# A change to a kernel

A Trainium2 kernel in Tile for eight cores. Each change is traced through the code before it is run; then its result is given, and at the end why.

## The inputs

From the reference program:

~~~python
D_MODEL = 1024
BATCH = 1
SEQ = 512
DEPTH = 1
MLA_HEADS = 8
MLA_NOPE_DIM = 64
MLA_ROPE_DIM = 32
MLA_V_DIM = 64
MLA_Q_RANK = 256
MLA_KV_RANK = 128
MOBA_HEADS = 8
MOBA_HEAD_DIM = 64
MOBA_BLOCK = 256
MOBA_TOPK = 3
MOBA_Q_CHUNK = 32
D_FF = 4 * D_MODEL
ROPE_THETA = 10000.0
NORM_EPS = 1e-6
Q_BLOCK = 128
NEG_INF = -1e30
MLA_WIDTH = MLA_HEADS * MLA_V_DIM
MOBA_WIDTH = MOBA_HEADS * MOBA_HEAD_DIM
MIX_WIDTH = MLA_WIDTH + MOBA_WIDTH
IN_COLS = MLA_Q_RANK + MLA_KV_RANK + MLA_ROPE_DIM + 3 * MOBA_WIDTH
kernel_name = 'hymba_mla_moba_sandwich_layer'
_drawn_inputs = setup_float32
def setup_float32(seed: int = 0) -> dict:
    key = jax.random.key(0)
    ks = jax.random.split(key, 14)
    def nrm(k, shape, scale):
        return jax.random.normal(k, shape, jnp.float32) * scale
    def gain(k, n):
        return 1.0 + 0.05 * jax.random.normal(k, (DEPTH, n), jnp.float32)
    return {
        'x': nrm(ks[0], (BATCH, SEQ, D_MODEL), 1.0),
        'attn_pre_g': gain(ks[1], D_MODEL),
        'w_in': nrm(ks[2], (DEPTH, D_MODEL, IN_COLS), D_MODEL ** -0.5),
        'mla_q_norm_g': gain(ks[3], MLA_Q_RANK),
        'w_mla_q_up': nrm(ks[4], (DEPTH, MLA_Q_RANK, MLA_HEADS * (MLA_NOPE_DIM + MLA_ROPE_DIM)), MLA_Q_RANK ** -0.5),
        'mla_kv_norm_g': gain(ks[5], MLA_KV_RANK),
        'w_mla_kv_up': nrm(ks[6], (DEPTH, MLA_KV_RANK, MLA_HEADS * (MLA_NOPE_DIM + MLA_V_DIM)), MLA_KV_RANK ** -0.5),
        'w_out': nrm(ks[7], (DEPTH, MIX_WIDTH, D_MODEL), MIX_WIDTH ** -0.5),
        'attn_post_g': gain(ks[8], D_MODEL),
        'mlp_pre_g': gain(ks[9], D_MODEL),
        'w_up': nrm(ks[10], (DEPTH, D_MODEL, D_FF), D_MODEL ** -0.5),
        'w_down': nrm(ks[11], (DEPTH, D_FF, D_MODEL), D_FF ** -0.5),
        'mlp_post_g': gain(ks[12], D_MODEL),
    }
def setup_float32(seed=0):
    import zlib
    import numpy as np
    out = dict(_drawn_inputs(seed))
    spreads = {}
    factors = {}
    for name, (base, spread) in spreads.items():
        noise = np.random.default_rng([zlib.crc32(name.encode()), seed]).standard_normal(out[name].shape)
        drawn = base * np.exp(spread * noise) if base else spread * noise
        out[name] = __import__('jax').numpy.asarray(drawn.astype(out[name].dtype))
    for name, factor in factors.items():
        out[name] = (out[name] * factor).astype(out[name].dtype)
    return out
def setup_inputs():
    return {k: jnp.asarray(v).astype(jnp.bfloat16) for k, v in setup_float32(0).items()}
~~~

## The kernel

This version passes the check below. Parts that the changes do not touch are left out, as marked.

~~~python
import math
import ml_dtypes
import numpy as np
import concourse.bass as bass
from concourse import mybir
BF = mybir.dt.bfloat16
F32 = mybir.dt.float32
ACT = mybir.ActivationFunctionType
ALU = mybir.AluOpType
AX = mybir.AxisListType
GROUPS = [list(range(8))]
EPS = 1e-6
S, D = 512, 1024
def input_shard_spec():
    eight = ("core_a", "core_b", "hbm")
    return {
        "x": (None, eight, None),
        "w_mla_q_up": (None, None, eight),
        "w_mla_kv_up": (None, None, eight),
        "w_up": (None, None, eight),
        "w_down": (None, eight, None),
    }
def _tables():
    bf = ml_dtypes.bfloat16
    pos = np.arange(S, dtype=np.float32)
    def angles(half):
        inv = (1.0 / (np.float32(10000.0) ** (np.arange(half, dtype=np.float32) / np.float32(half)))).astype(np.float32)
        return pos[:, None] * inv[None, :]
    a64 = angles(32)
    a32 = angles(16)
    cs = np.concatenate([np.cos(a64).T, np.sin(a64).T], axis=1)
    tabm = np.concatenate([np.cos(a32)[:, np.arange(32) % 16].T, np.sin(a32)[:, np.arange(32) % 16].T], axis=0).astype(bf)
    sel = np.zeros((128, 64), np.float32)
    for k in range(128):
        for e in range(2):
            sel[k, 32 * e + 16 * e + k % 16] = 1.0
    pa = np.arange(128)
    pair = ((pa[:, None] % 32 == pa[None, :] % 32) / 1024.0).astype(np.float32)
    hsel = np.zeros((4, 128), np.float32)
    hsel[pa // 32, pa] = 1.0
    hrows = np.zeros((128, 128), np.float32)
    hrows[0:4] = hsel
    tabs = np.concatenate([sel, hrows, pair], axis=1).astype(bf)
    kr = np.zeros((8, 64, 64), np.float32)
    for r in range(8):
        for t in range(64):
            tok = 64 * r + t
            c, s = np.cos(a32[tok]), np.sin(a32[tok])
            kr[r, t] = np.concatenate([c, c, -s, s])
    return cs.astype(bf), tabs, tabm, kr
def kernel(tc, ins, outs):
    nc = tc.nc
    PE, DVE, SC, GP, SP = nc.tensor, nc.vector, nc.scalar, nc.gpsimd, nc.sync
    ET = mybir.EngineType
# ... lines 55 to 59 left out
    def low():
        return nc.allow_low_precision(reason="sums of 256 squares, accumulated in fp32, rounded once as matmul operands")
    def after(inst, earlier):
        tc.add_manual_dep(
            inst.ins,
            earlier.ins.name,
            mybir.DependencyInfo(mybir.DependencyClass.Sync, mybir.DependencyReason.DATA),
            reason="keep the DMA engines free for the exchange",
        )
    with tc.sbuf_pool(name="sb", bufs=1) as sb, tc.psum_pool(name="ps", bufs=7) as ps, tc.psum_pool(
        name="pw", bufs=1
    ) as pw:
        def T(name, shape, dt=BF):
            return sb.tile(shape, dt, name=name)
        def bank(dt=F32):
            return ps.tile([128, 1024 if dt == BF else 512], dt, name="bank", tag="bank")
        uTo = T("uTo", [128, 8, 64])
        uTg = [T(f"uTg{i}", [128, 4, 512]) for i in range(2)]
        cTo = T("cTo", [128, 4, 64])
        cTg = [T("cTg0", [128, 8, 2, 64]), T("cTg1", [128, 512])]
        kT = [T(f"kT{h}", [128, 512]) for h in range(2)]
        mixT = T("mixT", [128, 8, 64])
        mixR = T("mixR", [128, 8, 64])
        u2To = T("u2To", [128, 2, 2, 4, 32])
        u2Tg = [T(f"u2Tg{i}", [128, 8, (2, 2, 4, 4, 4)[i], 32]) for i in range(5)]
        yP = [T(f"yP{i}", [128, 1024]) for i in range(4)]
        yR = [T(f"yR{i}", [128, 1024]) for i in range(4)]
        oB = [T(f"oB{i}", [128, 256]) for i in range(3)]
        oG = [T(f"oG{i}", [(32, 16, 16)[i], 8, 1024]) for i in range(3)]
        shared = [uTg[0], uTg[1], *cTg, kT[0], mixR, *u2Tg, *yR, *oG]
        wt = T("wt", [128, 512])
        wps = pw.tile([128, 512], F32, name="wps")
        def warm(n, cols=512):
            for _ in range(n):
                PE.matmul(wps[:, 0:cols], wt[:, 0:128], wt[:, 0:cols], start=True, stop=True)
        with (
            tc.collective(replica_groups=GROUPS, shared_outs=[t[:] for t in shared], sems=30) as cc,
            tc.manual_schedule(engines={ET.PE, ET.SP, ET.Pool}),
        ):
            sems = iter(cc.sems)
            def exchange(dst, src, **pattern):
                sem = next(sems)
                inc = cc.remote_dma_broadcast_einops(dst, src, remote_sem=sem, **pattern)
                trigger = cc.last_trigger
                cc.wait_inc(sem, inc, acquire=[dst])
                return trigger
# ... lines 106 to 111 left out
            g8 = T("g8", [8, 128])
            SP.dma_start(out=g8[:], in_=ins["attn_pre_g"][0].rearrange("(k p) -> k p", p=128))
            SP.dma_start(out=wlat[:, 4:8], in_=w_in[:, 4:8, 0:416])
            SC.preload_act_table_set("natural_log_exp_and_others")
            ones = T("ones", [128, 128])
            DVE.memset(ones[:], 1.0)
            zeros = T("zeros", [128, 128])
            DVE.memset(zeros[:], 0.0)
            def select(dst, src, pattern, base, step, op, fill):
                GP.affine_select(
                    out=dst, in_=src, pattern=pattern, compare_op=op, fill=fill, base=base, channel_multiplier=step
                )
            ident_t = T("ident", [128, 128])
            ident = ident_t[:]
            select(ident, ones[:], [[-1, 128]], 0, 1, ALU.is_equal, 0.0)
            pid_gp = GP.partition_id()
            krt = T("krt", [64, 64], F32)
            GP.dma_start(out=krt[:], in_=kr_d[bass.ds(pid_gp, 1), :, :])
            rot_t = T("rot", [128, 128])
            rotm = rot_t[:]
            rot4 = rotm.rearrange("p (b h i) -> p b h i", b=2, h=2)
            zero4 = zeros[:].rearrange("p (b h i) -> p b h i", b=2, h=2)
            select(rot4[:, :, 0], zero4[:, :, 0], [[-64, 2], [-1, 32]], -32, 1, ALU.not_equal, -1.0)
            select(rot4[:, :, 1], zero4[:, :, 1], [[-64, 2], [-1, 32]], 0, 1, ALU.not_equal, 1.0)
            pid = SP.partition_id()
            gl = T("gl", [4, 128])
            DVE.memset(gl[:], 1.0)
# ... lines 139 to 160 left out
            def rsq(name, ms, lo=0, hi=128, power=-0.5, bias=None):
                ln = sb.tile([128, 1], F32, name=f"ln_{name}")
                SC.activation(ln[lo:hi], ms, ACT.Ln, bias=epst[lo:hi] if bias is None else bias)
                r = sb.tile([128, 1], F32, name=f"r_{name}")
                SC.activation(r[lo:hi], ln[lo:hi], ACT.Exp, scale=power)
                return r
# ... lines 167 to 180 left out
            for i in range(2):
# ... lines 182 to 186 left out
                sent_u = DVE.tensor_tensor(
                    uTo[:, 4 * i : 4 * i + 4],
                    tp[:, 0:256].rearrange("p (k t) -> p k t", k=4),
                    gT0[:, 4 * i : 4 * i + 4].unsqueeze(2).broadcast_to([128, 4, 64]),
                    ALU.mult,
                )
                exchange(
                    uTg[i][:].rearrange("p k (r t) -> p k r t", r=8), uTo[:, 4 * i : 4 * i + 4], repeat="R p k t -> S p k R t"
                )
            mask_n_t = T("mask_n", [128, 128])
            mask_n = mask_n_t[:]
            select(mask_n, zeros[:], [[-1, 128]], 0, 1, ALU.is_ge, -1e30)
            GP.memset(kT[1][64:65, :], 0.0)
            GP.memset(qT[1][64:65, :], 0.0)
            for h in range(2):
                GP.memset(va[h][:, :, 64:65], 1.0)
            wqu = T("wqu", [128, 2, 128])
            first = SP.dma_start(out=wqu[:, :, 0:96], in_=ins["w_mla_q_up"][0].rearrange("(k p) c -> p k c", p=128))
            after(first, sent_u)
            wkvu = T("wkvu", [128, 128])
            SP.dma_start(out=wkvu[:], in_=ins["w_mla_kv_up"][0])
            tabs = T("tabs", [128, 320])
            SP.dma_start(out=wv[:, 0:3], in_=w_in[:, 0:3, bass.ds(pid * 64 + 1440, 64)])
            sel = [tabs[:, 0:32], tabs[:, 32:64]]
            hsel, pair = tabs[0:4, 64:192], tabs[:, 192:320]
            gpost = T("gpost", [4, 768])
            SP.dma_start(out=gpost[:, 0:256], in_=ins["attn_post_g"][0].rearrange("(c f) -> c f", c=4))
            SP.dma_start(out=gpost[:, 256:512], in_=ins["mlp_pre_g"][0].rearrange("(c f) -> c f", c=4))
            SP.dma_start(out=gpost[:, 512:768], in_=ins["mlp_post_g"][0].rearrange("(c f) -> c f", c=4))
            lps, lps2 = bank(), bank()
            for i in range(2):
                for k in range(4 * i, 4 * i + 4):
# ... lines 219 to 251 left out
            qps = bank()
            def project_qk(lo, hi):
                for k in range(lo, hi):
                    PE.matmul(qps[:], wqk[:, k, :], uTg[k // 4][:, k % 4, :], start=k == 0, stop=k == 7)
# ... lines 256 to 277 left out
            t2 = T("t2", [128, 512])
            tabm = T("tabm", [128, 512])
            after(SP.dma_start(out=tabm[64:128, :], in_=tabm_d[:, :]), sent_c)
            SP.dma_start(out=wv[:, 3:8], in_=w_in[:, 3:8, bass.ds(pid * 64 + 1440, 64)])
            SP.dma_start(out=tabs[:], in_=tabs_d[:, :])
            wo = T("wo", [128, 8, 1024])
            wo_d = ins["w_out"][0].rearrange("(t r p) d -> t p r d", t=2, p=64)
            for i in range(2):
                for t in range(2):
                    SP.dma_start(out=wo[64 * t : 64 * t + 64, 4 * i : 4 * i + 4], in_=wo_d[t, :, 4 * i : 4 * i + 4])
                if i == 0:
                    xo = T("xo", [128, 2, 256])
                    for c in range(4):
                        SP.dma_start(
                            out=xo[32 * c : 32 * c + 32], in_=ins["x"][0].rearrange("(e t) (c f) -> c t e f", e=2, c=4)[c]
                        )
            wup = T("wup", [128, 8, 512])
            wdn = T("wdn", [128, 4, 1024])
            wup_d = ins["w_up"][0].rearrange("(k p) c -> p k c", p=128)
            wdn_d = ins["w_down"][0].rearrange("(k p) c -> p k c", p=128)
            SP.dma_start(out=wup[:, 0:4], in_=wup_d[:, 0:4])
            after(GP.tensor_scalar(wqu[:, :, 96:112], wqu[:, :, 80:96], -1.0, None, ALU.mult), sent_c)
            after(GP.tensor_copy(wqu[:, :, 112:128], wqu[:, :, 64:80]), sent_c)
            class Head:
                def __init__(self, h):
                    self.h = h
                    self.rows = (128, 65)[h]
                    self.nm = T(f"nm{h}", [128, 4], F32)
                    self.rec = T(f"rec{h}", [128, 4], F32)
                    self.dm = T(f"dm{h}", [128, 4, 128])
                    self.pT = {}
                    self.o, self.p, self.where, self.whereT = {}, {}, {}, {}
                def scores(self, tiles):
                    h, n_, b, off = self.h, self.rows, bank(), 0
                    for i in tiles:
                        n = 128 * (i + 1)
                        s_ = self.where[i] = b[:, off : off + n]
                        PE.matmul(s_, qT[h][0:n_, n - 128 : n], kT[h][0:n_, 0:n], start=True, stop=False)
                        PE.matmul(s_[:, n - 128 : n], ident, mask_n, start=False, stop=True)
                        off += n
                def scoresT(self, tiles):
                    h, n_, b, off = self.h, self.rows, bank(), 0
                    for i in tiles:
                        q = slice(128 * i, 128 * i + 128)
                        s_ = self.whereT[i] = b[:, off : off + 128 * (i + 1)].rearrange("p (j q) -> p j q", q=128)
                        for j in range(i + 1):
                            PE.matmul(
                                s_[:, j], kT[h][0:n_, 128 * j : 128 * j + 128], qT[h][0:n_, q], start=off == j == 0, stop=False
                            )
                        PE.matmul(s_[:, i], mask_n, ident, start=False, stop=False)
                        off += 128 * (i + 1)
                def maximum(self, i):
                    DVE.tensor_reduce(self.nm[:, i : i + 1], self.where[i], AX.X, ALU.max, negate=True)
                def diagonal(self, i):
                    DVE.tensor_scalar(self.dm[:, i], ident, self.nm[:, i : i + 1], None, ALU.mult)
                def probsT(self, i):
                    rhs = self.dm[:, i].unsqueeze(1).broadcast_to([128, i + 1, 128])
                    PE.matmul(self.whereT[i], ones[:], rhs, start=False, stop=True)
                    self.pT[i] = T(f"pT{i}", [128, i + 1, 128])
                    SC.activation(self.pT[i][:], self.whereT[i], ACT.Exp)
                def probs(self, i):
                    p = self.p[i] = T(f"p{self.h}{i}", [128, i + 1, 128])
                    SC.activation(
                        p[:], self.where[i].rearrange("p (j k) -> p j k", k=128), ACT.Exp, bias=self.nm[:, i : i + 1]
                    )
                def transpose(self, lo, hi):
                    b, off = bank(BF), 0
                    for i in range(lo, hi):
                        for j in range(i + 1):
                            PE.transpose(b[:, off : off + 128], self.p[i][:, j], ident)
                            off += 128
                    t, off = T(f"pTt{lo}", [128, off]), 0
                    for i in range(lo, hi):
                        self.pT[i] = t[:, off : off + 128 * (i + 1)].rearrange("p (j q) -> p j q", q=128)
                        off += 128 * (i + 1)
                    return t[:], b[:, 0:off]
                def values(self, lo, hi):
                    b = bank()
                    for i in range(lo, hi):
                        for j in range(i + 1):
                            PE.matmul(
                                b[:, 65 * (i - lo) : 65 * (i - lo) + 65], self.pT[i][:, j], va[self.h][:, j, :], start=j == 0, stop=j == i
                            )
                    self.o[lo] = b[:, 0 : 65 * (hi - lo)].rearrange("p (i d) -> p i d", d=65)
                def normalise(self, lo, hi):
                    h = self.h
                    DVE.reciprocal(self.rec[:, lo:hi].unsqueeze(2), self.o[lo][:, :, 64:65])
                    DVE.tensor_tensor(
                        on[:, lo:hi, 64 * h : 64 * h + 64],
                        self.o[lo][:, :, 0:64],
                        self.rec[:, lo:hi].unsqueeze(2).broadcast_to([128, hi - lo, 64]),
                        ALU.mult,
                    )
            on = T("on", [128, 4, 128])
            def mix(lo, hi):
                b = bank(BF)
                for i in range(lo, hi):
                    PE.transpose(b[:, 128 * (i - lo) : 128 * (i - lo) + 128], on[:, i, :], ident)
                return mixT[:, 2 * lo : 2 * hi, :], b[:, 0 : 128 * (hi - lo)].rearrange("p (s t) -> p s t", t=64)
            def evac(pair):
                return SC.activation(*pair, ACT.Copy)
            moba, mla = Head(1), Head(0)
            def project_v(ks):
                for k in ks:
                    for r in range(4):
                        PE.matmul(
                            vps[:, 64 * r : 64 * r + 64],
                            uTg[k // 4][:, k % 4, 128 * r : 128 * r + 128],
                            wv[:, k, :],
                            start=k == r == 0,
                            stop=k == 7 and r == 3,
                        )
            with tc.manual_schedule(engines={ET.DVE, ET.Activation}):
                SC.activation(qraw[:], qps[:], ACT.Copy)
                DVE.tensor_tensor(t1[:], qraw[:], cosq[:], ALU.mult)
                GP.tensor_tensor(t2[:, 256:512], qraw[:, 256:512], sinq[:, 256:512], ALU.mult)
                DVE.tensor_tensor(t2[:, 0:256], qraw[:, 0:256], sinq[:, 0:256], ALU.mult)
                mq, mk, mv, rps, vps = bank(), bank(), bank(), bank(), bank()
                for k in range(2):
                    PE.matmul(mq[:], wqu[:, k, :], cTg[0][:, :, k, :], start=k == 0, stop=k == 1)
                PE.matmul(mk[0:64, :], wkvu[:, 0:64], cTg[1][:], start=True, stop=True)
                SC.activation(qT[0][:], mq[:], ACT.Copy, scale=scale[0])
                SC.activation(kT[0][0:64, :], mk[0:64, :], ACT.Copy)
                DVE.tensor_tensor(qT[0][64:128, :], qT[0][64:128, :], tabm[64:128, :], ALU.mult)
                for r in range(4):
                    PE.matmul(
                        mv[:, 64 * r : 64 * r + 64],
                        cTg[1][:, 128 * r : 128 * r + 128],
                        wkvu[:, 64:128],
                        start=r == 0,
                        stop=r == 3,
                    )
                DVE.tensor_copy(va[0][:, :, 0:64], mv[:, 0:256].rearrange("p (q d) -> p q d", q=4))
                project_v(range(3))
                PE.matmul(rps[:], ident, t1[:], start=True, stop=False)
                PE.matmul(rps[:], rotm, t2[:], start=False, stop=True)
                mla.scores((1,))
                mla.scores((3,))
                mla.scores((2, 0))
                SC.activation(qT[1][0:64, :], rps[0:64, :], ACT.Copy, scale=scale[1])
                SC.activation(kT[1][0:64, :], rps[64:128, :], ACT.Copy)
                project_v(range(3, 8))
                for tiles in ((1,), (3,), (2, 0)):
                    for i in tiles:
                        mla.maximum(i)
                    for i in tiles:
                        mla.probs(i)
                moba.scores((3,))
                moba.scores((2,))
                moba.scores((1, 0))
                moba.maximum(3)
                moba.maximum(2)
                moba.diagonal(3)
                moba.maximum(1)
                moba.diagonal(2)
                moba.maximum(0)
                moba.diagonal(1)
                moba.diagonal(0)
                DVE.tensor_copy(va[1][:, :, 0:64], vps[:, 0:256].rearrange("p (q d) -> p q d", q=4))
                moba.scoresT((3,))
                moba.scoresT((2,))
                evac(mla.transpose(3, 4))
                evac(mla.transpose(0, 3))
                moba.probsT(3)
                moba.scoresT((1,))
                moba.scoresT((0,))
                moba.probsT(2)
                moba.probsT(1)
                moba.probsT(0)
                mla.values(0, 4)
                mla.normalise(0, 4)
                moba.values(1, 4)
                moba.normalise(1, 4)
                moba.values(0, 1)
                moba.normalise(0, 1)
                evac(mix(1, 4))
                sent_m = DVE.tensor_copy(*mix(0, 1))
            exchange(mixR[:], mixT[:], rearrange="R p S t -> S p R t")
            g_rows = T("g_rows", [128, 768])
            for i, n in ((0, 512), (512, 256)):
                gps = bank()
                PE.matmul(gps[:, 0:n], hsel, gpost[:, i : i + n], start=True, stop=True)
                after(SC.activation(g_rows[:, i : i + n], gps[:, 0:n], ACT.Copy), sent_m)
            gg = T("gg", [128, 256])
            GP.tensor_tensor(gg[:], g_rows[:, 0:256], g_rows[:, 256:512], ALU.mult)
            xg = T("xg", [128, 2, 256])
            for e in range(2):
                GP.tensor_tensor(xg[:, e], xo[:, e], g_rows[:, 256:512], ALU.mult)
            after(SP.dma_start(out=wup[:, 4:8], in_=wup_d[:, 4:8]), sent_m)
            SP.dma_start(out=wdn[:, 0:2], in_=wdn_d[:, 0:2])
            warm(5)
            ss1 = T("ss1", [128, 2])
            ss2 = T("ss2", [128, 2])
            r2 = T("r2", [128, 2], F32)
# ... lines 472 to 474 left out
            def project_out(e, between=None):
                yps = bank()
                for r in range(8):
                    for c in range(4):
                        PE.matmul(
                            yps[32 * c : 32 * c + 32, 0:256],
                            mixR[:, r, 32 * e : 32 * e + 32],
                            wo[:, r, 256 * c : 256 * c + 256],
                            start=r == 0,
                            stop=r == 7,
# ... lines 485 to 494 left out
            def norm(e):
                mps = bank()
                PE.matmul(mps[:, 0:1], pair, ss1[:, e : e + 1], start=True, stop=True)
                r1[e] = rsq(f"1{e}", mps[:, 0:1])
            def residual(e, between):
                r = r1[e]
                for j in range(2):
# ... lines 502 to 515 left out
                    else:
                        exchange(u2Tg[2 * e + j + 1][:], u2To[:, e, j], repeat="R p c t -> S p R c t")
                    if j == 0:
                        between()
                after(DVE.tensor_tensor(tp1[:, e], ty[e][:, 0:256], g_rows[:, 0:256], ALU.mult), evac)
                if e == 0:
                    after(SP.dma_start(out=wdn[:, 2:4], in_=wdn_d[:, 2:4]), evac)
                after(DVE.scalar_tensor_tensor(h1[:, e], tp1[:, e], r[:], xo[:, e], ALU.mult, ALU.add), evac)
                with low():
                    SC.activation(junk[:, 0:256], h1[:, e], ACT.Square, accum_out=ss2[:, e : e + 1])
# ... lines 526 to 531 left out
            def u2(e, j, c):
                return u2Tg[c // 2][:, :, c % 2, :] if e == j == 0 else u2Tg[2 * e + j + 1][:, :, c, :]
            def up(e, f, z, js, cs=range(4), between=None):
                for j in js:
                    if j == 1 and between is not None:
                        between()
                    for c in cs:
                        PE.matmul(
                            z[:, 0:256],
                            wup[:, 2 * c + j, 128 * f : 128 * f + 128],
                            u2(e, j, c).rearrange("p r (i a) -> p i r a", i=2),
                            start=j == c == 0,
                            stop=j == 1 and c == 3,
                        )
            def relu2(e, f, z):
                relu = T(f"relu{e}{f}", [128, 256], F32)
                SC.activation(relu[:], z[:, 0:256], ACT.Relu)
                DVE.scalar_tensor_tensor(aT[:, f, e], z[:, 0:256], 0.0, relu[:], ALU.max, ALU.mult)
            def down(q, h, between=None):
                c = slice(512 * h, 512 * h + 512)
                def tokens(f):
                    return aT[:, f, q // 2, 128 * (q % 2) : 128 * (q % 2) + 128]
# ... lines 554 to 580 left out
            class Last:
                def __init__(self, n, e, quarters):
                    self.n, self.e, self.quarters = n, e, quarters
                def reduce(self, i):
                    if i == self.quarters[0]:
                        self.ps = bank()
                    for c in range(4):
                        PE.matmul(
                            self.ps[32 * c : 32 * c + 32, 0:256],
                            sel[i],
                            yR[2 * self.e + i][:, 256 * c : 256 * c + 256],
                            start=i == self.quarters[0],
                            stop=i == self.quarters[-1],
                            tile_position=(0, 32 * c),
                        )
                def squares(self):
                    e = self.e
                    self.ss = T(f"ssf{self.n}", [128, 1])
                    self.t = T(f"tf{self.n}", [128, 256], F32)
                    with tc.high_priority(), low():
                        SC.activation(
                            junk[:, 0:256], self.ps[:, 0:256], ACT.Square, scale=r2[:, e : e + 1], accum_out=self.ss[:]
                        )
                        DVE.scalar_tensor_tensor(
                            self.t[:], self.ps[:, 0:256], r2[:, e : e + 1], g_rows[:, 512:768], ALU.mult, ALU.mult
                        )
                def send(self):
                    n, e = self.n, self.e
                    with tc.high_priority():
                        mps = bank()
                        PE.matmul(mps[:, 0:1], pair, self.ss[:], start=True, stop=True)
                        r = rsq(f"f{n}", mps[:, 0:1])
                        DVE.scalar_tensor_tensor(oB[n][:], self.t[:], r[:], h1[:, e], ALU.mult, ALU.add)
                def gather(self):
                    n, lo, rows = self.n, 16 * self.quarters[0], 16 * len(self.quarters)
                    for c in range(4):
                        p = slice(32 * c + lo, 32 * c + lo + rows)
                        exchange(oG[n][:, :, 256 * c : 256 * c + 256], oB[n][p, :], repeat="R p f -> S p R f")
                def store(self, queues, behind=None):
                    lo, rows = 16 * self.quarters[0], 16 * len(self.quarters)
                    for i, queue in enumerate(queues):
                        cols = slice(512 * i, 512 * i + 512)
                        d = queue.dma_start(out=ov[self.e][lo : lo + rows, :, cols], in_=oG[self.n][:, :, cols])
                        if behind is not None and i == 1:
                            after(d, behind)
# ... lines 626 to 671 left out
~~~

## The check

Each version is built for the chip and then run in the instruction-level simulator with its race detector on. The run must end, and the outputs must be finite and agree with the reference within bounds. A version can fail by a data race, a semaphore race, a deadlock, NaN or inf, wrong values, a read of memory that it has not written, or a refusal by the build. The simulator fills memory that was never written with NaN and refuses most reads of bytes that still belong to an earlier tile. Tile gives a tile its slot at its first write; tiles of one tag take their slots in the order in which the code first writes them, while other ready work may be reordered; a deadlock over slots is found when the kernel is built. The race detector takes semaphore waits and drains, with what follows from them, as order. Queue order serves between TensorE's matmuls and transposes, except in the row-tile case below; on another engine it does not order a compute instruction's write after an earlier compute instruction's read, whatever the distance. It also counts as data races, when nothing orders them, two engines on one PSUM bank and 32-partition quadrant, reads included; two matmuls from different row tiles of one tiling mode into one bank and quadrant; and two Pool instructions in which different Q7 cores both read or both write the same 16 partitions, the cores being counted from each operand's start partition. A wait on an engine's compute instruction covers its earlier compute instructions. Most reads of SBUF or PSUM bytes last written under another tensor's name are refused, padding included.

## Change 1, to the kernel above

~~~diff
--- before.py
+++ after.py
@@ -29,18 +29,15 @@
     a64 = angles(32)
     a32 = angles(16)
     cs = np.concatenate([np.cos(a64).T, np.sin(a64).T], axis=1)
-    tabm = np.concatenate([np.cos(a32)[:, np.arange(32) % 16].T, np.sin(a32)[:, np.arange(32) % 16].T], axis=0).astype(bf)
+    tabm = np.concatenate([np.cos(a32)[:, np.arange(32) % 16].T, np.sin(a32)[:, np.arange(32) % 16].T], axis=0)
+    tabm = tabm.reshape(64, 8, 2, 32).transpose(0, 2, 1, 3).reshape(64, 512).astype(bf)
     sel = np.zeros((128, 64), np.float32)
     for k in range(128):
         for e in range(2):
             sel[k, 32 * e + 16 * e + k % 16] = 1.0
     pa = np.arange(128)
     pair = ((pa[:, None] % 32 == pa[None, :] % 32) / 1024.0).astype(np.float32)
-    hsel = np.zeros((4, 128), np.float32)
-    hsel[pa // 32, pa] = 1.0
-    hrows = np.zeros((128, 128), np.float32)
-    hrows[0:4] = hsel
-    tabs = np.concatenate([sel, hrows, pair], axis=1).astype(bf)
+    tabs = np.concatenate([sel, pair], axis=1).astype(bf)
     kr = np.zeros((8, 64, 64), np.float32)
     for r in range(8):
         for t in range(64):
@@ -78,15 +75,15 @@
         cTo = T("cTo", [128, 4, 64])
         cTg = [T("cTg0", [128, 8, 2, 64]), T("cTg1", [128, 512])]
         kT = [T(f"kT{h}", [128, 512]) for h in range(2)]
-        mixT = T("mixT", [128, 8, 64])
-        mixR = T("mixR", [128, 8, 64])
+        mixT = [T(f"mixT{e}", [128, 8, 32]) for e in range(2)]
+        mixR = [T(f"mixR{e}", [128, 8, 32]) for e in range(2)]
         u2To = T("u2To", [128, 2, 2, 4, 32])
         u2Tg = [T(f"u2Tg{i}", [128, 8, (2, 2, 4, 4, 4)[i], 32]) for i in range(5)]
         yP = [T(f"yP{i}", [128, 1024]) for i in range(4)]
         yR = [T(f"yR{i}", [128, 1024]) for i in range(4)]
         oB = [T(f"oB{i}", [128, 256]) for i in range(3)]
         oG = [T(f"oG{i}", [(32, 16, 16)[i], 8, 1024]) for i in range(3)]
-        shared = [uTg[0], uTg[1], *cTg, kT[0], mixR, *u2Tg, *yR, *oG]
+        shared = [uTg[0], uTg[1], *cTg, kT[0], *mixR, *u2Tg, *yR, *oG]
         wt = T("wt", [128, 512])
         wps = pw.tile([128, 512], F32, name="wps")
         def warm(n, cols=512):
@@ -115,7 +112,7 @@
             SC.preload_act_table_set("natural_log_exp_and_others")
             ones = T("ones", [128, 128])
             DVE.memset(ones[:], 1.0)
-            zeros = T("zeros", [128, 128])
+            zeros = T("zeros", [128, 256])
             DVE.memset(zeros[:], 0.0)
             def select(dst, src, pattern, base, step, op, fill):
                 GP.affine_select(
@@ -130,7 +127,7 @@
             rot_t = T("rot", [128, 128])
             rotm = rot_t[:]
             rot4 = rotm.rearrange("p (b h i) -> p b h i", b=2, h=2)
-            zero4 = zeros[:].rearrange("p (b h i) -> p b h i", b=2, h=2)
+            zero4 = zeros[:, 0:128].rearrange("p (b h i) -> p b h i", b=2, h=2)
             select(rot4[:, :, 0], zero4[:, :, 0], [[-64, 2], [-1, 32]], -32, 1, ALU.not_equal, -1.0)
             select(rot4[:, :, 1], zero4[:, :, 1], [[-64, 2], [-1, 32]], 0, 1, ALU.not_equal, 1.0)
             pid = SP.partition_id()
@@ -193,9 +190,11 @@
                 exchange(
                     uTg[i][:].rearrange("p k (r t) -> p k r t", r=8), uTo[:, 4 * i : 4 * i + 4], repeat="R p k t -> S p k R t"
                 )
-            mask_n_t = T("mask_n", [128, 128])
-            mask_n = mask_n_t[:]
-            select(mask_n, zeros[:], [[-1, 128]], 0, 1, ALU.is_ge, -1e30)
+            mask = [T(f"mask{e}", [128, 256]) for e in range(2)]
+            for e in range(2):
+                for r in range(4):
+                    p = slice(32 * r, 32 * r + 32)
+                    select(mask[e][p, :], zeros[p, :], [[-1, 256]], 64 * r + 32 * e, 1, ALU.is_ge, -1e30)
             GP.memset(kT[1][64:65, :], 0.0)
             GP.memset(qT[1][64:65, :], 0.0)
             for h in range(2):
@@ -205,14 +204,10 @@
             after(first, sent_u)
             wkvu = T("wkvu", [128, 128])
             SP.dma_start(out=wkvu[:], in_=ins["w_mla_kv_up"][0])
-            tabs = T("tabs", [128, 320])
+            tabs = T("tabs", [128, 192])
             SP.dma_start(out=wv[:, 0:3], in_=w_in[:, 0:3, bass.ds(pid * 64 + 1440, 64)])
             sel = [tabs[:, 0:32], tabs[:, 32:64]]
-            hsel, pair = tabs[0:4, 64:192], tabs[:, 192:320]
-            gpost = T("gpost", [4, 768])
-            SP.dma_start(out=gpost[:, 0:256], in_=ins["attn_post_g"][0].rearrange("(c f) -> c f", c=4))
-            SP.dma_start(out=gpost[:, 256:512], in_=ins["mlp_pre_g"][0].rearrange("(c f) -> c f", c=4))
-            SP.dma_start(out=gpost[:, 512:768], in_=ins["mlp_post_g"][0].rearrange("(c f) -> c f", c=4))
+            pair = tabs[:, 64:192]
             lps, lps2 = bank(), bank()
             for i in range(2):
                 for k in range(4 * i, 4 * i + 4):
@@ -280,22 +275,32 @@
             after(SP.dma_start(out=tabm[64:128, :], in_=tabm_d[:, :]), sent_c)
             SP.dma_start(out=wv[:, 3:8], in_=w_in[:, 3:8, bass.ds(pid * 64 + 1440, 64)])
             SP.dma_start(out=tabs[:], in_=tabs_d[:, :])
+            g_rows = T("g_rows", [128, 768])
             wo = T("wo", [128, 8, 1024])
+            xo = T("xo", [128, 2, 256])
             wo_d = ins["w_out"][0].rearrange("(t r p) d -> t p r d", t=2, p=64)
-            for i in range(2):
+            def load_wo(i):
                 for t in range(2):
                     SP.dma_start(out=wo[64 * t : 64 * t + 64, 4 * i : 4 * i + 4], in_=wo_d[t, :, 4 * i : 4 * i + 4])
-                if i == 0:
-                    xo = T("xo", [128, 2, 256])
-                    for c in range(4):
-                        SP.dma_start(
-                            out=xo[32 * c : 32 * c + 32], in_=ins["x"][0].rearrange("(e t) (c f) -> c t e f", e=2, c=4)[c]
-                        )
+            def load_gain(i, name):
+                for c in range(4):
+                    SP.dma_start(
+                        out=g_rows[32 * c : 32 * c + 32, 256 * i : 256 * i + 256],
+                        in_=ins[name][:, 256 * c : 256 * c + 256].broadcast_to([32, 256]),
+                    )
+            load_wo(0)
+            for c in range(4):
+                SP.dma_start(
+                    out=xo[32 * c : 32 * c + 32], in_=ins["x"][0].rearrange("(e t) (c f) -> c t e f", e=2, c=4)[c]
+                )
+            load_gain(0, "attn_post_g")
+            load_gain(1, "mlp_pre_g")
+            load_wo(1)
             wup = T("wup", [128, 8, 512])
             wdn = T("wdn", [128, 4, 1024])
             wup_d = ins["w_up"][0].rearrange("(k p) c -> p k c", p=128)
             wdn_d = ins["w_down"][0].rearrange("(k p) c -> p k c", p=128)
-            SP.dma_start(out=wup[:, 0:4], in_=wup_d[:, 0:4])
+            SP.dma_start(out=wup[:, 0:2], in_=wup_d[:, 0:2])
             after(GP.tensor_scalar(wqu[:, :, 96:112], wqu[:, :, 80:96], -1.0, None, ALU.mult), sent_c)
             after(GP.tensor_copy(wqu[:, :, 112:128], wqu[:, :, 64:80]), sent_c)
             class Head:
@@ -304,79 +309,71 @@
                     self.rows = (128, 65)[h]
                     self.nm = T(f"nm{h}", [128, 4], F32)
                     self.rec = T(f"rec{h}", [128, 4], F32)
-                    self.dm = T(f"dm{h}", [128, 4, 128])
-                    self.pT = {}
-                    self.o, self.p, self.where, self.whereT = {}, {}, {}, {}
-                def scores(self, tiles):
-                    h, n_, b, off = self.h, self.rows, bank(), 0
-                    for i in tiles:
-                        n = 128 * (i + 1)
-                        s_ = self.where[i] = b[:, off : off + n]
-                        PE.matmul(s_, qT[h][0:n_, n - 128 : n], kT[h][0:n_, 0:n], start=True, stop=False)
-                        PE.matmul(s_[:, n - 128 : n], ident, mask_n, start=False, stop=True)
-                        off += n
-                def scoresT(self, tiles):
-                    h, n_, b, off = self.h, self.rows, bank(), 0
-                    for i in tiles:
-                        q = slice(128 * i, 128 * i + 128)
-                        s_ = self.whereT[i] = b[:, off : off + 128 * (i + 1)].rearrange("p (j q) -> p j q", q=128)
-                        for j in range(i + 1):
-                            PE.matmul(
-                                s_[:, j], kT[h][0:n_, 128 * j : 128 * j + 128], qT[h][0:n_, q], start=off == j == 0, stop=False
-                            )
-                        PE.matmul(s_[:, i], mask_n, ident, start=False, stop=False)
-                        off += 128 * (i + 1)
-                def maximum(self, i):
-                    DVE.tensor_reduce(self.nm[:, i : i + 1], self.where[i], AX.X, ALU.max, negate=True)
-                def diagonal(self, i):
-                    DVE.tensor_scalar(self.dm[:, i], ident, self.nm[:, i : i + 1], None, ALU.mult)
-                def probsT(self, i):
-                    rhs = self.dm[:, i].unsqueeze(1).broadcast_to([128, i + 1, 128])
-                    PE.matmul(self.whereT[i], ones[:], rhs, start=False, stop=True)
-                    self.pT[i] = T(f"pT{i}", [128, i + 1, 128])
-                    SC.activation(self.pT[i][:], self.whereT[i], ACT.Exp)
-                def probs(self, i):
-                    p = self.p[i] = T(f"p{self.h}{i}", [128, i + 1, 128])
+                    self.p = {(e, g): T(f"p{h}{e}{g}", [128, 256 * (g + 1)]) for e in range(2) for g in range(2)}
+                    self.pT = [T(f"pT{h}{e}", [128, 6, 128]) for e in range(2)]
+                    self.s, self.o = {}, {}
+                    for g in range(2):
+                        GP.memset(self.p[0, g][:, 256 * g + 224 : 256 * g + 256], 0.0)
+                @staticmethod
+                def keys(e, g):
+                    return 256 * g + 224 + 32 * e
+                def scores(self, e, g):
+                    h, n_, b, n = self.h, self.rows, bank(), self.keys(e, g)
+                    q = slice(256 * e + 128 * g, 256 * e + 128 * g + 128)
+                    PE.matmul(b[:, 0:n], qT[h][0:n_, q], kT[h][0:n_, 0:n], start=True, stop=False)
+                    PE.matmul(b[:, 256 * g : n], ident, mask[e][:, 0 : n - 256 * g], start=False, stop=True)
+                    self.s[e, g] = b[:, 0:n]
+                def maximum(self, e, g):
+                    i = 2 * e + g
+                    DVE.tensor_reduce(self.nm[:, i : i + 1], self.s[e, g], AX.X, ALU.max, negate=True)
+                def probs(self, e, g):
+                    i = 2 * e + g
                     SC.activation(
-                        p[:], self.where[i].rearrange("p (j k) -> p j k", k=128), ACT.Exp, bias=self.nm[:, i : i + 1]
+                        self.p[e, g][:, 0 : self.keys(e, g)], self.s[e, g], ACT.Exp, bias=self.nm[:, i : i + 1]
                     )
-                def transpose(self, lo, hi):
-                    b, off = bank(BF), 0
-                    for i in range(lo, hi):
-                        for j in range(i + 1):
-                            PE.transpose(b[:, off : off + 128], self.p[i][:, j], ident)
-                            off += 128
-                    t, off = T(f"pTt{lo}", [128, off]), 0
-                    for i in range(lo, hi):
-                        self.pT[i] = t[:, off : off + 128 * (i + 1)].rearrange("p (j q) -> p j q", q=128)
-                        off += 128 * (i + 1)
-                    return t[:], b[:, 0:off]
-                def values(self, lo, hi):
+                def transpose(self, e):
+                    b = bank(BF)[:, 0:768].rearrange("p (j q) -> p j q", q=128)
+                    for j in range(6):
+                        g, k = (0, j) if j < 2 else (1, j - 2)
+                        PE.transpose(b[:, j], self.p[e, g][:, 128 * k : 128 * k + 128], ident)
+                    return self.pT[e][:], b
+                def values(self, e):
                     b = bank()
-                    for i in range(lo, hi):
-                        for j in range(i + 1):
-                            PE.matmul(
-                                b[:, 65 * (i - lo) : 65 * (i - lo) + 65], self.pT[i][:, j], va[self.h][:, j, :], start=j == 0, stop=j == i
-                            )
-                    self.o[lo] = b[:, 0 : 65 * (hi - lo)].rearrange("p (i d) -> p i d", d=65)
-                def normalise(self, lo, hi):
+                    for j in range(6):
+                        g, k = (0, j) if j < 2 else (1, j - 2)
+                        PE.matmul(
+                            b[:, 65 * g : 65 * g + 65],
+                            self.pT[e][:, j],
+                            va[self.h][:, k, :],
+                            start=k == 0,
+                            stop=k == 2 * g + 1,
+                        )
+                    self.o[e] = b[:, 0:130].rearrange("p (g d) -> p g d", d=65)
+                def reciprocal(self, e):
+                    DVE.reciprocal(self.rec[:, 2 * e : 2 * e + 2].unsqueeze(2), self.o[e][:, :, 64:65])
+                def normalise(self, e):
                     h = self.h
-                    DVE.reciprocal(self.rec[:, lo:hi].unsqueeze(2), self.o[lo][:, :, 64:65])
                     DVE.tensor_tensor(
-                        on[:, lo:hi, 64 * h : 64 * h + 64],
-                        self.o[lo][:, :, 0:64],
-                        self.rec[:, lo:hi].unsqueeze(2).broadcast_to([128, hi - lo, 64]),
+                        on[e][:, :, 64 * h : 64 * h + 64],
+                        self.o[e][:, :, 0:64],
+                        self.rec[:, 2 * e : 2 * e + 2].unsqueeze(2).broadcast_to([128, 2, 64]),
                         ALU.mult,
                     )
-            on = T("on", [128, 4, 128])
-            def mix(lo, hi):
+            on = [T(f"on{e}", [128, 2, 128]) for e in range(2)]
+            def mix(e):
                 b = bank(BF)
-                for i in range(lo, hi):
-                    PE.transpose(b[:, 128 * (i - lo) : 128 * (i - lo) + 128], on[:, i, :], ident)
-                return mixT[:, 2 * lo : 2 * hi, :], b[:, 0 : 128 * (hi - lo)].rearrange("p (s t) -> p s t", t=64)
+                for g in range(2):
+                    PE.transpose(b[:, 128 * g : 128 * g + 128], on[e][:, g, :], ident)
+                return mixT[e][:], b[:, 0:256].rearrange("p (s t) -> p s t", t=32)
+            def halves(t):
+                return t.rearrange("p (e r i) -> p e r i", e=2, r=8)
+            def cores(t):
+                return t.rearrange("p (r e i) -> p e r i", e=2, r=8)
             def evac(pair):
                 return SC.activation(*pair, ACT.Copy)
             moba, mla = Head(1), Head(0)
+            gg = T("gg", [128, 256])
+            xg = T("xg", [128, 2, 256])
             def project_v(ks):
                 for k in ks:
                     for r in range(4):
@@ -392,11 +389,11 @@
                 DVE.tensor_tensor(t1[:], qraw[:], cosq[:], ALU.mult)
                 GP.tensor_tensor(t2[:, 256:512], qraw[:, 256:512], sinq[:, 256:512], ALU.mult)
                 DVE.tensor_tensor(t2[:, 0:256], qraw[:, 0:256], sinq[:, 0:256], ALU.mult)
-                mq, mk, mv, rps, vps = bank(), bank(), bank(), bank(), bank()
+                mq, mk, mv, rps = bank(), bank(), bank(), bank()
                 for k in range(2):
                     PE.matmul(mq[:], wqu[:, k, :], cTg[0][:, :, k, :], start=k == 0, stop=k == 1)
                 PE.matmul(mk[0:64, :], wkvu[:, 0:64], cTg[1][:], start=True, stop=True)
-                SC.activation(qT[0][:], mq[:], ACT.Copy, scale=scale[0])
+                SC.activation(halves(qT[0][:]), cores(mq[:]), ACT.Copy, scale=scale[0])
                 SC.activation(kT[0][0:64, :], mk[0:64, :], ACT.Copy)
                 DVE.tensor_tensor(qT[0][64:128, :], qT[0][64:128, :], tabm[64:128, :], ALU.mult)
                 for r in range(4):
@@ -408,64 +405,62 @@
                         stop=r == 3,
                     )
                 DVE.tensor_copy(va[0][:, :, 0:64], mv[:, 0:256].rearrange("p (q d) -> p q d", q=4))
-                project_v(range(3))
                 PE.matmul(rps[:], ident, t1[:], start=True, stop=False)
                 PE.matmul(rps[:], rotm, t2[:], start=False, stop=True)
-                mla.scores((1,))
-                mla.scores((3,))
-                mla.scores((2, 0))
-                SC.activation(qT[1][0:64, :], rps[0:64, :], ACT.Copy, scale=scale[1])
+                mla.scores(0, 0)
+                mla.scores(0, 1)
                 SC.activation(kT[1][0:64, :], rps[64:128, :], ACT.Copy)
+                for g in range(2):
+                    mla.maximum(0, g)
+                    mla.probs(0, g)
+                vps = bank()
+                project_v(range(3))
+                mla.scores(1, 0)
+                mla.maximum(1, 0)
+                moba.scores(0, 0)
+                moba.scores(0, 1)
+                for g in range(2):
+                    moba.maximum(0, g)
+                    moba.probs(0, g)
+                DVE.tensor_copy(*mla.transpose(0))
                 project_v(range(3, 8))
-                for tiles in ((1,), (3,), (2, 0)):
-                    for i in tiles:
-                        mla.maximum(i)
-                    for i in tiles:
-                        mla.probs(i)
-                moba.scores((3,))
-                moba.scores((2,))
-                moba.scores((1, 0))
-                moba.maximum(3)
-                moba.maximum(2)
-                moba.diagonal(3)
-                moba.maximum(1)
-                moba.diagonal(2)
-                moba.maximum(0)
-                moba.diagonal(1)
-                moba.diagonal(0)
-                DVE.tensor_copy(va[1][:, :, 0:64], vps[:, 0:256].rearrange("p (q d) -> p q d", q=4))
-                moba.scoresT((3,))
-                moba.scoresT((2,))
-                evac(mla.transpose(3, 4))
-                evac(mla.transpose(0, 3))
-                moba.probsT(3)
-                moba.scoresT((1,))
-                moba.scoresT((0,))
-                moba.probsT(2)
-                moba.probsT(1)
-                moba.probsT(0)
-                mla.values(0, 4)
-                mla.normalise(0, 4)
-                moba.values(1, 4)
-                moba.normalise(1, 4)
-                moba.values(0, 1)
-                moba.normalise(0, 1)
-                evac(mix(1, 4))
-                sent_m = DVE.tensor_copy(*mix(0, 1))
-            exchange(mixR[:], mixT[:], rearrange="R p S t -> S p R t")
-            g_rows = T("g_rows", [128, 768])
-            for i, n in ((0, 512), (512, 256)):
-                gps = bank()
-                PE.matmul(gps[:, 0:n], hsel, gpost[:, i : i + n], start=True, stop=True)
-                after(SC.activation(g_rows[:, i : i + n], gps[:, 0:n], ACT.Copy), sent_m)
-            gg = T("gg", [128, 256])
+                SC.activation(va[1][:, :, 0:64], vps[:, 0:256].rearrange("p (q d) -> p q d", q=4), ACT.Copy)
+                mla.scores(1, 1)
+                mla.maximum(1, 1)
+                mla.probs(1, 0)
+                mla.probs(1, 1)
+                DVE.tensor_copy(*moba.transpose(0))
+                mla.values(0)
+                mla.reciprocal(0)
+                mla.normalise(0)
+                moba.values(0)
+                moba.reciprocal(0)
+                moba.normalise(0)
+                sent_m = evac(mix(0))
+                exchange(mixR[0][:], mixT[0][:], rearrange="R p S t -> S p R t")
+                after(SP.dma_start(out=wup[:, 2:4], in_=wup_d[:, 2:4]), sent_m)
+                SP.dma_start(out=wup[:, 4:6], in_=wup_d[:, 4:6])
+                moba.scores(1, 0)
+                moba.scores(1, 1)
+                for g in range(2):
+                    moba.maximum(1, g)
+                    moba.probs(1, g)
+                DVE.tensor_copy(*mla.transpose(1))
+                mla.values(1)
+                mla.reciprocal(1)
+                mla.normalise(1)
+                pT = moba.transpose(1)
+                DVE.tensor_copy(*pT)
+                moba.values(1)
+                moba.reciprocal(1)
+                moba.normalise(1)
+                sent_m = evac(mix(1))
+                exchange(mixR[1][:], mixT[1][:], rearrange="R p S t -> S p R t")
+                after(SP.dma_start(out=wup[:, 6:8], in_=wup_d[:, 6:8]), sent_m)
+                load_gain(2, "mlp_post_g")
             GP.tensor_tensor(gg[:], g_rows[:, 0:256], g_rows[:, 256:512], ALU.mult)
-            xg = T("xg", [128, 2, 256])
             for e in range(2):
                 GP.tensor_tensor(xg[:, e], xo[:, e], g_rows[:, 256:512], ALU.mult)
-            after(SP.dma_start(out=wup[:, 4:8], in_=wup_d[:, 4:8]), sent_m)
-            SP.dma_start(out=wdn[:, 0:2], in_=wdn_d[:, 0:2])
-            warm(5)
             ss1 = T("ss1", [128, 2])
             ss2 = T("ss2", [128, 2])
             r2 = T("r2", [128, 2], F32)
@@ -478,7 +473,7 @@
                     for c in range(4):
                         PE.matmul(
                             yps[32 * c : 32 * c + 32, 0:256],
-                            mixR[:, r, 32 * e : 32 * e + 32],
+                            mixR[e][:, r, :],
                             wo[:, r, 256 * c : 256 * c + 256],
                             start=r == 0,
                             stop=r == 7,
@@ -519,7 +514,8 @@
                         between()
                 after(DVE.tensor_tensor(tp1[:, e], ty[e][:, 0:256], g_rows[:, 0:256], ALU.mult), evac)
                 if e == 0:
-                    after(SP.dma_start(out=wdn[:, 2:4], in_=wdn_d[:, 2:4]), evac)
+                    after(SP.dma_start(out=wdn[:, 0:2], in_=wdn_d[:, 0:2]), evac)
+                    SP.dma_start(out=wdn[:, 2:4], in_=wdn_d[:, 2:4])
                 after(DVE.scalar_tensor_tensor(h1[:, e], tp1[:, e], r[:], xo[:, e], ALU.mult, ALU.add), evac)
                 with low():
                     SC.activation(junk[:, 0:256], h1[:, e], ACT.Square, accum_out=ss2[:, e : e + 1])
~~~

### Trace

1. The diff in order.
   - `tabm`: columns permuted to (e, r, i). `hsel` leaves `tabs`, now 192 wide.
   - `mixT`/`mixR`: split into two [128, 8, 32] tiles; `shared` follows.
   - `zeros`: widened to 256; `zero4` reads columns 0:128.
   - `mask[e]`: eight Pool selects replace `mask_n`.
   - `gpost` and its loads go; `g_rows` is loaded by DMA. `wo`, `xo`, `wup` and `wdn` loads are regrouped.
   - `Head`: rewritten around (e, g), with new tiles `p`, `pT`, and pad memsets.
   - `on`, `mix`, `halves`, `cores`: new forms. `gg` and `xg` are named earlier.
   - Main block: new order, `qT[0]` permuted, `vps` taken later, two mix exchanges.
   - After it: `g_rows` matmuls and `warm(5)` removed. `project_out` reads `mixR[e]`.

2. Tables. Row t = 64r + 32e + i; `reshape(64, 8, 2, 32).transpose(0, 2, 1, 3)` puts t at 256e + 32r + i. `halves(qT[0][:])` is addressed (e, r, i) and `cores(mq[:])` reads (r, e, i) as e, r, i. Token 0 goes to column 0, token 32 to 256, token 64 to 32, token 511 to 511. The in-place multiply with `tabm[64:128, :]` then meets the same order. `tabs` is 64 + 128 = 192 columns, and `pair = tabs[:, 64:192]` matches.

3. Masks. For local row block rr and lane i, the select value is 64rr + 32e + i - k. Query tile (e, g) holds tokens 256g + 64rr + 32e + i, and the masked columns start at key 256g. For e=0, rr=0, i=0 only k=0 stays; for e=0, rr=3, i=31 keys up to 223 stay, and `keys(0, g)` gives 224 or 480. For e=1, rr=3, i=31 gives 255 against 256 columns. Causality holds, provided the channel count starts at the operand's first partition, as the local base implies. Each slice starts at 0, 32, 64 or 96, and all operands are SBUF tiles, legal for Pool. `zeros` is memset to full width first.

4. Padding. Does `transpose(0)` read columns that `probs` did not write? `probs(0, 0)` writes 0:224 and `probs(0, 1)` writes 0:480. The transposes read 0:256 and 0:512. `GP.memset(self.p[0, g][:, 256 * g + 224 : 256 * g + 256], 0.0)` covers 224:256 and 480:512. For e=1 the exponentials write 256 and 512. Every byte of `p` has a writer; the memset and exponential regions are disjoint.

5. PSUM accumulation. `scores(1, 1)` writes 512 fp32 columns, one bank; the mask matmul adds onto 256:512 without `start`. In `values`, g=0 runs start at k=0 and stop at k=1, then g=1 starts at column 65. That start clears bits across the bank and quadrants, yet leaves data, and g=0 has already ended, so the Trainium skill's "PSUM — Partial Sum Buffer" permits it. `transpose` fills 768 bf16, 1536 bytes, an aligned even run.

6. Slots. Seven `bank` slots. `mq`, `mk`, `mv`, `rps`, two score banks and `vps` make seven; by `vps`, `mq` and `mk` have queued ACT readers and `mv` its DVE reader, ahead of anything that needs later banks. The tightest stretch holds `vps`, mla (1,0), moba (0,0) and (0,1), the mla transpose and mla (1,1). `vps` ends with the ACT copy after `project_v(range(3, 8))`. ACT then reads mla (1,0), whose maximum sits earlier in the DVE order. No wait points at something behind itself.

7. Inputs of the moba scores. `scores` reads `qT[h][0:n_, q]`, with `rows = (128, 65)[h]`: for h=1, partitions 0:65, columns 0:128 for (0,0), 128:256 for (0,1), up to 384:512 for (1,1). `kT[1]` rows 0:64 are written by `SC.activation(kT[1][0:64, :], rps[64:128, :], ACT.Copy)` and row 64 by the Pool memset. For `qT[1]`, row 64 comes from `GP.memset(qT[1][64:65, :], 0.0)`. Who writes rows 0:64?

8. The old writer was `SC.activation(qT[1][0:64, :], rps[0:64, :], ACT.Copy, scale=scale[1])`. The diff removes it between the mla scores and the `kT[1]` copy. The added lines there are `mla.scores(0, 0)`, `mla.scores(0, 1)`, and then the retained `kT[1]` copy. Going through the remaining added lines: `halves(...)` is called once, on `qT[0]`; the multiply writes `qT[0][64:128, :]`; later ACT writes go to `p`, `va[1]` and `mixT`. None names `qT[1]`. `rps[0:64]` is computed by the `ident` and `rotm` matmuls and now has no reader.

9. Could left-out lines supply those rows? The rotated query exists only after the `rps` matmuls, and everything from there to the exchanges is printed. The hidden earlier lines are unchanged. Nothing printed initialises rows 0:64; the printed memset touches one row. Thus PE at `moba.scores(0, 0)` takes a stationary operand [65, 128] whose first 64 partitions were never written. The bytes are the simulator's NaN fill, or those of an earlier owner.

10. Remaining places. `mix(e)` gives (s, t) with t=32: tile g, row block rr becomes s = 4g + rr, the destination core, matching `mixR[e][:, r, :]` and the old `32 * e` slice. `load_gain` writes partitions 32c to 32c+31 from `[1, 256]` broadcasts; a repeating source is allowed. `gg` reads columns 0:512, loaded by the first two gains; columns 512:768 come from the third. `project_out` is partly left out, so its internal waits are not judged. The mix exchanges use one semaphore more than before out of 30; the full count lies partly in left-out lines.

11. Weighing. The layout, masks, padding and banks close. The unwritten `qT[1][0:64, :]` does not, and it is met on every schedule at the first moba score matmul. Its consequence would be NaN scores on the way, but the cause and first event is the read of never-written memory. The forecast is therefore a read of unwritten memory, ahead of NaN.

Verdict before the run: it reads memory that it has not written, or goes out of bounds (chance of passing: 3 in 100).

### Result

The version read memory that it had not written, or went out of bounds.

~~~text
concourse.bass_interp.WorkerFailure: Worker process crashed during simulation: 1 (exit code 1), 2 (exit code 1), 4 (exit code 1), 6 (exit code 1), 7 (exit code 1)
Worker 1 raised RuntimeError: Attempt to read data for sbuf tensor qT1_185 (id: 54) accessed memory that's partially uninitialized
(The other workers' errors are in this exception's `raised`, and on stderr.)
~~~

## Trying a fix

Step 8 found it: the `qT1` of the message is `qT[1]`, whose rows 0:64 lost their copy from `rps[0:64, :]`, so worker 1 and its peers meet them unwritten. The copy must return in (e, r, i) column order, because `scores` slices both heads at `256 * e + 128 * g`.

~~~diff
--- before.py
+++ after.py
@@ -410,4 +410,5 @@
                 mla.scores(0, 0)
                 mla.scores(0, 1)
+                SC.activation(halves(qT[1][0:64, :]), cores(rps[0:64, :]), ACT.Copy, scale=scale[1])
                 SC.activation(kT[1][0:64, :], rps[64:128, :], ACT.Copy)
                 for g in range(2):
~~~

The copy gives rows 0:64 all 512 columns before `moba.scores(0, 0)`, and row 64 keeps its memset. It takes no new tile or bank, and both readers of `rps` sit on one engine, so no bank is shared across engines. What remains is a possible fault: the mask selects read `zeros` from slices starting at 32, 64 and 96, on other Q7 cores than the earlier selects. Left-out lines add a little doubt. Chance of passing: 77 in 100.

The patched version passed the check.

The pass confirms that the missing copy was the fault, and the patch cures it: it feeds `qT[1]` again, gives up no part of the change and adds no order beyond what reading `rps` and writing `qT[1]` need. The try's "no bank is shared across engines" holds for the readers alone: TensorE writes the bank of `rps` that ScalarE reads, and the copy waits for those matmuls. The feared fault over `zeros` did not show: the run reported no race between the mask selects and the earlier selects. The printed message gives the error of worker 1 alone. The patched version was not run on a chip.

## Why change 1 failed

A matmul operand needs a writer for every row it covers; a write to one row of a tile does not serve its neighbours. The rule comes from the stated check, which refuses such a read of memory that was not written. Before the change the scaled copy of `rps[0:64, :]` filled those rows ahead of every moba score.

A chip would be harmed too. By the code, the scores would be computed from whatever SBUF held, never from the rotated query in `rps[0:64]`, so the moba half of `mixT`, and through `project_out` the output, would be wrong (not run).

The trace in hindsight. Step 8 decided it, by going through the added lines and finding none that writes `qT[1]`; step 7 set the question and step 9 followed it to the matmul. The pass of the patched version, which differs by the one copy, settles the doubts left open: the mask geometry, the pad memsets, the slot order of step 6, the semaphore count of step 10 and the assumption in step 3 about where Pool's channel count starts, all as far as the check goes. Step 9 rested partly on left-out lines, where it says that the hidden earlier lines are unchanged and cannot hold the rotated query; the message bears that out. Step 10 left `project_out` unjudged, and the pass covers it in the simulator only.

To carry over. When a change regroups a block and permutes the layout of paired buffers, list for each buffer that is still read every row range and its writer; a remaining write to one row, such as a bias row memset, does not cover the rest.
